# A change to a kernel

A Trainium2 kernel in Tile. Each change is traced through the code before it is run; then its result is given, and at the end why.

## The inputs

From the reference program:

~~~python
D_MODEL = 1024
BATCH = 1
SEQ = 1024
DEPTH = 2
DEC_BATCH = 8
DEC_SEQ = 8
PAST_LEN = 2048
PAGE_SIZE = 128
N_HEADS = 8
HEAD_DIM = 64
ROT_DIM = HEAD_DIM // 4
ROPE_THETA = 500000.0
CONV_WIDTH = 3
D_FF = -(-8 * D_MODEL // (3 * 256)) * 256
Q_BLOCK = 128
LN_EPS = 1e-5
SUBLN_EPS = 1e-5
ALPHA = (2 * DEPTH) ** 0.25
BETA = (8 * DEPTH) ** -0.25
SCALE = HEAD_DIM ** -0.5
ATTN_LAYER = 1
kernel_name = "hybrid_shortconv_diffattn_decoder_step"
_drawn_inputs = setup_inputs
def setup_inputs(seed: int = 0) -> dict:
    key = jax.random.key(seed)
    ks = jax.random.split(key, 24)
    D, F, f32 = D_MODEL, D_FF, jnp.float32
    n_pages = PAST_LEN // PAGE_SIZE
    n_used = DEC_BATCH * n_pages
    n_pool = n_used + max(1, n_used // 4)
    nrm = lambda k, shp: jax.random.normal(k, shp, f32)
    page_table = jax.random.permutation(ks[5], n_pool)[:n_used].astype(jnp.int32).reshape(DEC_BATCH, n_pages)
    return {
        "x_prompt": nrm(ks[0], (BATCH, SEQ, D)),
        "x_sample": nrm(ks[1], (DEC_BATCH, DEC_SEQ, D)),
        "state_conv": nrm(ks[2], (DEC_BATCH, CONV_WIDTH - 1, D)),
        "cache_k": nrm(ks[3], (n_pool, PAGE_SIZE, 2 * N_HEADS, HEAD_DIM)),
        "cache_v": nrm(ks[4], (n_pool, PAGE_SIZE, N_HEADS, 2 * HEAD_DIM)),
        "page_table": page_table,
        "w_conv_in": nrm(ks[6], (D, 3 * D)) * D ** -0.5,
        "w_conv": nrm(ks[7], (CONV_WIDTH, D)) * CONV_WIDTH ** -0.5,
        "w_conv_out": nrm(ks[8], (D, D)) * (D ** -0.5 * BETA),
        "w_qkv": nrm(ks[9], (D, 3 * D)) * D ** -0.5,
        "lambda_q1": nrm(ks[10], (HEAD_DIM,)) * 0.1,
        "lambda_k1": nrm(ks[11], (HEAD_DIM,)) * 0.1,
        "lambda_q2": nrm(ks[12], (HEAD_DIM,)) * 0.1,
        "lambda_k2": nrm(ks[13], (HEAD_DIM,)) * 0.1,
        "subln_g": 1.0 + 0.02 * nrm(ks[14], (2 * HEAD_DIM,)),
        "w_attn_out": nrm(ks[15], (D, D)) * (D ** -0.5 * BETA),
        "ln_mix_g": 1.0 + 0.02 * nrm(ks[16], (DEPTH, D)),
        "ln_mix_b": 0.02 * nrm(ks[17], (DEPTH, D)),
        "w_ffn_in": nrm(ks[18], (DEPTH, D, 2 * F)) * D ** -0.5,
        "w_ffn_out": nrm(ks[19], (DEPTH, F, D)) * (F ** -0.5 * BETA),
        "ln_ffn_g": 1.0 + 0.02 * nrm(ks[20], (DEPTH, D)),
        "ln_ffn_b": 0.02 * nrm(ks[21], (DEPTH, D)),
    }
def setup_inputs(seed=0):
    import zlib
    import numpy as np
    out = dict(_drawn_inputs(seed))
    spreads = {}
    factors = {'lambda_q1': 8.0, 'lambda_q2': 3.509, 'subln_g': 8.0}
    for name, (base, spread) in spreads.items():
        noise = np.random.default_rng([zlib.crc32(name.encode()), seed]).standard_normal(out[name].shape)
        drawn = base * np.exp(spread * noise) if base else spread * noise
        out[name] = __import__('jax').numpy.asarray(drawn.astype(out[name].dtype))
    for name, factor in factors.items():
        out[name] = (out[name] * factor).astype(out[name].dtype)
    return out
~~~

## The kernel

This version passes the check below. Parts that the changes do not touch are left out, as marked.

~~~python
import math
from contextlib import ExitStack
from itertools import chain, cycle
import concourse.bass as bass
import concourse.tile as tile
from concourse import mybir
from concourse._compat import with_exitstack
F32 = mybir.dt.float32
F32R = mybir.dt.float32r
BF16 = mybir.dt.bfloat16
I32 = mybir.dt.int32
AF = mybir.ActivationFunctionType
ALU = mybir.AluOpType
AX = mybir.AxisListType
PSUM = bass.MemoryType.PSUM
P = 128
D = 1024
KT = D // P
NS = 64
NP = 1024
NT = NS + NP
CH = ((0, 364), (364, 362), (726, 362))
TT = (0,) + tuple(NS + P * i for i in range(NP // P))
F = 2816
FT = F // P
NSEQ = 8
DS = 8
NPAGE = 16
NH = 8
NPOOL = 160
SK = NPAGE * P
ALPHA = 4.0 ** 0.25
SCALE = 0.125
EPS = 1e-5
LAM_INIT = 0.8 - 0.6 * math.exp(-0.3)
class Ring:
    def __init__(self, *pools):
        self.pools = cycle(pools)
    def tile(self, *args, **kw):
        return next(self.pools).tile(*args, **kw)
@with_exitstack
def decoder_kernel(ctx: ExitStack, tc: tile.TileContext, i_: dict, o_: dict):
    nc = tc.nc
    PE, ACT, DVE, POOL, SP = nc.tensor, nc.scalar, nc.vector, nc.gpsimd, nc.sync
    cst = ctx.enter_context(tc.tile_pool(name="cst", bufs=1))
    rawp = ctx.enter_context(tc.tile_pool(name="rawp", bufs=3))
    wsp = ctx.enter_context(tc.tile_pool(name="wsp", bufs=9))
    sml = ctx.enter_context(tc.tile_pool(name="sml", bufs=4))
    drp = ctx.enter_context(tc.tile_pool(name="drp", bufs=1, space=bass.MemoryType.DRAM))
    ident = cst.tile([P, P], F32, name="ident")
    xTh = cst.tile([P, KT, NT], F32R, name="xTh")
    xTl = cst.tile([P, KT, NT], F32R, name="xTl")
    mhalf = cst.tile([P, 1], F32, name="mhalf")
    POOL.memset(mhalf, -0.5)
    q_dram = drp.tile([NP, D], F32, name="q_dram")
    x2_dram = drp.tile([NP, D], F32, name="x2_dram")
    s2_dram = drp.tile([P, 512], F32, name="s2_dram")
    pairs = cst.tile([P, P], F32, name="pairs")
    def fv(ap):
        return ap.bitcast(F32)
    def split_to(hi, lo, src, eng=None):
        ACT.copy(hi, src)
        (eng or DVE).tensor_tensor(lo, src, fv(hi), op=ALU.subtract)
    def load_split(src, width=D, eng=None, sub=None, lo_raw=False):
        raw = rawp.tile([P, width], F32, name="raw", tag="raw")
        (eng or SP).dma_start(raw, src)
        hi = wsp.tile([P, width], F32R, name="whi", tag="w")
        lp, tag = (rawp, "raw") if lo_raw else (wsp, "w")
        lo = lp.tile([P, width], F32R, name="wlo", tag=tag)
        split_to(hi, lo, raw, sub)
        return hi, lo, raw
    def passes(ah, al, bh, bl):
        return ((ah, bh), (ah, bl), (al, bh))
    def rstd_of(src, scale, bias):
        t = sml.tile([P, 1], F32, name="rs_t", tag="rs_t")
        n = src.shape[0]
        POOL.tensor_scalar(t[:n], src, scale, bias, op0=ALU.mult, op1=ALU.add)
        r = sml.tile([P, 1], F32, name="rs_r", tag="rs_r")
        POOL.tensor_tensor(r[:n], t[:n], mhalf[:n], op=ALU.pow)
        return r
    def in_type(pin, src, consume, chunks=CH):
        wh, wl, _ = src if isinstance(src, tuple) else load_split(src)
        for c0, cw in chunks:
            ps = pin.tile([P, 512], F32, name="pin", tag="pin")
            for k in range(KT):
                for n, (a, b) in enumerate(passes(wh, wl, xTh, xTl)):
                    PE.matmul(
                        ps[:, :cw], a[:, k * P:(k + 1) * P], b[:, k, c0:c0 + cw],
                        start=(k == 0 and n == 0), stop=(k == KT - 1 and n == 2),
                    )
            consume(c0, cw, ps[:, :cw])
    def residual(a, ps, first, s):
        if first or s is not None:
            kw = {} if s is None else {"accum_out": s}
            DVE.scalar_tensor_tensor(a, a, ALPHA if first else 1.0, ps, op0=ALU.mult, op1=ALU.add, **kw)
        else:
            DVE.tensor_tensor(a, a, ps, op=ALU.add)
    def out_type(pout, st, acts, wts, first, ln=None, at=0):
        last = len(acts) - 1
        def sample():
            ss = sml.tile([P, 1], F32, name="lsms", tag="lsms", bufs=2) if ln else None
            ps = pout.tile([P, 512], F32, name="pouts", tag="pout")
            for j, ((_, _, hs), (_, _, raw)) in enumerate(zip(acts, wts)):
                for half in range(2):
                    PE.matmul(ps[half * NS:half * NS + NS, :], hs, raw[:, half * 512:half * 512 + 512],
                              start=(j == 0), stop=(j == last), skip_group_check=True)
            residual(st["s"], ps, first, ss)
            return ln_sample(pout, st, ss, ln) if ln else iter(())
        for t in range(8):
# ... lines 110 to 112 left out
            s = sml.tile([P, 2], F32, name="lsm", tag="lsm") if ln else None
            for hf in range(2):
                ps = pout.tile([P, 512], F32, name="pout", tag="pout")
# ... lines 116 to 129 left out
    def ln_prompt(st, t, s, ln):
        x = st[t]
        g, b = ln["gb"]
        nmu = sml.tile([P, 1], F32, name="nmu", tag="nmu")
        DVE.tensor_scalar(nmu, s[:, 0:1], s[:, 1:2], -1.0 / D, op0=ALU.add, op1=ALU.mult)
        junk = ln["pool"].tile([P, D], F32, name="junk", tag="gb", bufs=1)
        ss = sml.tile([P, 1], F32, name="lss", tag="lss")
# ... lines 137 to 149 left out
    def ln_sample(pout, st, s, ln):
        x = st["s"]
        gb = rawp.tile([P, 2, 512], F32, name="gbf", tag="raw")
# ... lines 153 to 158 left out
        ps = pout.tile([P, 1], F32, name="pln", tag="pout")
        PE.matmul(ps, pairs, s, start=True, stop=True)
        nmu = sml.tile([P, 1], F32, name="nmus", tag="nmus", bufs=2)
        DVE.tensor_scalar(nmu, ps, -1.0 / D, None, op0=ALU.mult)
        junk = ln["pool"].tile([P, D], F32, name="junk", tag="gb", bufs=1)
        ss = sml.tile([P, 1], F32, name="lsss", tag="lsss", bufs=2)
        ACT.activation(junk[:, :512], x, AF.Square, bias=nmu[:, 0:1], accum_out=ss)
        yield
        ps = pout.tile([P, 1], F32, name="pln", tag="pout")
        PE.matmul(ps, pairs, ss, start=True, stop=True)
        t = sml.tile([P, 1], F32, name="lts", tag="lts", bufs=2)
# ... lines 170 to 177 left out
        if ln["turn"]:
            ps = pout.tile([P, 4, 2, NS], F32, name="ptrs", tag="pout")
# ... lines 180 to 186 left out
    def to_xT(pout, x, t):
        cs = slice(NS + t * P, NS + t * P + P)
        for j in range(2):
            ps = pout.tile([P, 4, P], F32, name="ptr", tag="pout")
            for k in range(4):
                PE.transpose(ps[:, k, :], x[:, (4 * j + k) * P:(4 * j + k + 1) * P], ident)
            hi = xTh[:, 4 * j:4 * j + 4, cs]
            ACT.copy(hi, ps)
            DVE.tensor_tensor(xTl[:, 4 * j:4 * j + 4, cs], ps, fv(hi), op=ALU.subtract)
    def stream(pool, tag):
        st = {t: pool.tile([P, D], F32, name=f"{tag}{t}", tag=f"{tag}{t}") for t in range(8)}
        st["s"] = pool.tile([P, 512], F32, name=f"{tag}s", tag=f"{tag}s")
        return st
    def fold_load(dst, rows):
        for half in range(2):
            SP.dma_start(dst[half * NS:half * NS + NS, :], rows[:, half * 512:half * 512 + 512])
    def fold_store(rows, src):
        for half in range(2):
            SP.dma_start(rows[:, half * 512:half * 512 + 512], src[half * NS:half * NS + NS, :])
    def load_gb(pool, n):
        g = pool.tile([P, D], F32, name="lng", tag="lng")
        b = pool.tile([P, D], F32, name="lnb", tag="lnb")
        SP.dma_start(g, i_["ln_g"][n:n + 1, :].partition_broadcast(P))
        SP.dma_start(b, i_["ln_b"][n:n + 1, :].partition_broadcast(P))
        return g, b
    xsT = cst.tile([P, KT, NS], F32, name="xsT")
    with tc.tile_pool(name="accp", bufs=1) as accp, \
         ExitStack() as conv_stack, \
         tc.tile_pool(name="pout0", bufs=4, space=PSUM) as pout, \
         tc.tile_pool(name="pin0", bufs=4, space=PSUM) as pin:
        hp = conv_stack.enter_context(tc.tile_pool(name="hp", bufs=6, reuse_waits="tile"))
        tp = conv_stack.enter_context(tc.tile_pool(name="tp", bufs=1, reuse_waits="tile"))
        st = stream(accp, "acc")
        taps = accp.tile([P, KT, 3], F32, name="taps")
        stT = accp.tile([P, KT, NSEQ, 2], F32, name="stT")
        cpT = accp.tile([P, KT, 2], F32, name="cpT")
        csT = accp.tile([P, KT, NSEQ, 2], F32, name="csT")
        w1 = [rawp.tile([P, D], F32, name="raw", tag="raw"),
              wsp.tile([P, D], F32R, name="whi", tag="w"), wsp.tile([P, D], F32R, name="wlo", tag="w")]
        def first_half(n):
            cs = slice(n * 512, n * 512 + 512)
            ACT.dma_start(w1[0][:, cs], i_["wci"][1][:, cs])
            split_to(w1[1][:, cs], w1[2][:, cs], w1[0][:, cs])
        first = {1: (w1[1], w1[2], None)}
        off = 0
        for ci, (c0, cw) in enumerate(CH):
            for j in range(KT // 2):
                xr = hp.tile([P, 2, cw], F32, name="xr", tag="h")
                SP.dma_start(xr, i_["xT"][:, off:off + 2 * cw].rearrange("p (k t) -> p k t", k=2))
                off += 2 * cw
                if ci == 0 and j % 2 == 0:
                    first_half(j // 2)
                split_to(xTh[:, 2 * j:2 * j + 2, c0:c0 + cw], xTl[:, 2 * j:2 * j + 2, c0:c0 + cw], xr)
            if ci < 2:
                first[2 - 2 * ci] = load_split(i_["wci"][2 - 2 * ci])
        SP.dma_start(ident, i_["ident"])
        SP.dma_start(pairs, i_["pairs"])
        SP.dma_start(taps, i_["taps"])
        SP.dma_start(stT, i_["stT"])
        def conv_feature(f):
            gb = tp.tile([P, NT], F32, name="gb", tag="gb", bufs=1)
            gc = tp.tile([P, NT], F32, name="gc", tag="gc", bufs=1)
            u = tp.tile([P, 80 + 2 + NP], F32, name="u", tag="u", bufs=1)
# ... lines 250 to 252 left out
            def put_gb(c0, cw, ps):
                ACT.copy(gb[:, c0:c0 + cw], ps)
            def put_gc(c0, cw, ps):
                ACT.copy(gc[:, c0:c0 + cw], ps)
            def put_u(c0, cw, ps):
                s = 0
                if c0 == 0:
                    DVE.tensor_tensor(
                        us[:, :, 2:], ps[:, 0:NS].rearrange("p (q s) -> p q s", s=DS),
                        gc[:, 0:NS].rearrange("p (q s) -> p q s", s=DS), op=ALU.mult)
                    s = NS
                DVE.tensor_tensor(
                    u[:, 82 + c0 + s - NS:82 + c0 + cw - NS], ps[:, s:], gc[:, c0 + s:c0 + cw], op=ALU.mult)
            puts = ((1, put_gc), (2, put_u), (0, put_gb))
            for chunk in CH if f == 0 else (None,):
                for m, put in puts:
                    in_type(pin, first[m] if f == 0 else i_["wci"][3 * f + m], put, (chunk,) if chunk else CH)
            POOL.tensor_copy(cpT[:, f, :], u[:, 80 + NP:82 + NP])
            POOL.tensor_copy(csT[:, f, :, :], us[:, :, DS:])
            z = gc
            zs = z[:, 0:NS].rearrange("p (q s) -> p q s", s=DS)
            for a in range(3):
# ... lines 275 to 277 left out
                if a == 0:
                    DVE.tensor_scalar(zs, sa, tap, None, op0=ALU.mult)
                    DVE.tensor_scalar(z[:, NS:], pa, tap, None, op0=ALU.mult)
                else:
                    DVE.scalar_tensor_tensor(zs, sa, tap, zs, op0=ALU.mult, op1=ALU.add)
                    DVE.scalar_tensor_tensor(z[:, NS:], pa, tap, z[:, NS:], op0=ALU.mult, op1=ALU.add)
            DVE.tensor_tensor(z, z, gb, op=ALU.mult)
            zh = hp.tile([P, NT], F32R, name="zh", tag="h")
            zl = hp.tile([P, NT], F32R, name="zl", tag="h")
            split_to(zh, zl, z)
            zf = hp.tile([P, NS], F32, name="zf", tag="hs", bufs=5)
            POOL.tensor_copy(zf, z[:, 0:NS])
            return zh, zl, zf
        def run_chunks(pout, st, sizes, feat, wout, ln, early=None):
# ... lines 292 to 294 left out
            for f in range(n):
                pend.append((f, feat(f)))
                if f == 1 and early is not None:
                    early()
                if f == n - 1 or len(pend) == sizes[0] + 1 and len(sizes) > 1:
                    m = sizes.pop(0)
                    now, pend = pend[:m], pend[m:]
                    wts = [load_split(wout[q]) for q, _ in now]
                    out_type(pout, st, [h for _, h in now], wts, now[0][0] == 0, ln if f == n - 1 else None)
        def load_x():
            fold_load(st["s"], i_["xn"][0:NS, :])
            for t in range(8):
                SP.dma_start(st[t], i_["xn"][NS + t * P:NS + t * P + P, :])
        def norm(n, pool, gpool, turn, keep=None, keeps=lambda x: None):
            return {"n": n, "gb": load_gb(gpool, n), "pool": pool, "turn": turn, "keep": keep, "keeps": keeps}
        run_chunks(pout, st, (2, 2, 1, 3), conv_feature, i_["wco"], norm(0, tp, accp, True), load_x)
        POOL.dma_start(o_["conv_p"], cpT)
        POOL.dma_start(o_["conv_s"], csT)
        def ffn(layer, pin, pout, hp, tp, st, ln):
            def feature(f):
                sg = tp.tile([P, NT], F32, name="sg", tag="gb", bufs=1)
                hh = hp.tile([P, NT], F32R, name="hh", tag="h")
                hl = hp.tile([P, NT], F32R, name="hl", tag="h")
                hs = hp.tile([P, NS], F32, name="hs", tag="hs", bufs=5)
                def put_g(c0, cw, ps):
                    ACT.activation(sg[:, c0:c0 + cw], ps, AF.Silu)
                def put_u(c0, cw, ps):
                    cs = slice(c0, c0 + cw)
                    hf = tp.tile([P, 364], F32, name="hf", tag="hf")
                    DVE.tensor_tensor(hf[:, :cw], ps, sg[:, cs], op=ALU.mult)
                    split_to(hh[:, cs], hl[:, cs], hf[:, :cw])
                    if c0 == 0:
                        POOL.tensor_copy(hs, hf[:, 0:NS])
                in_type(pin, i_["wfi"][layer, 2 * f], put_g)
                in_type(pin, i_["wfi"][layer, 2 * f + 1], put_u)
                return hh, hl, hs
            run_chunks(pout, st, (2,) * 9 + (4,), feature, i_["wfo"][layer], ln)
        conv_stack.close()
        with tc.tile_pool(name="hf0", bufs=8, reuse_waits="tile") as hp, \
             tc.tile_pool(name="tf0", bufs=2, reuse_waits="tile") as tp:
            ffn(0, pin, pout, hp, tp, st,
                norm(1, tp, accp, "f32", x2_dram, lambda x: SP.dma_start(s2_dram, x)))
    with tc.tile_pool(name="kvp", bufs=1, reuse_waits="tile") as kvp, \
         tc.tile_pool(name="ap", bufs=1, reuse_waits="tile") as ap, \
         tc.tile_pool(name="ap2", bufs=2, reuse_waits="tile") as ap2, \
         tc.tile_pool(name="psb", bufs=2, space=PSUM) as psb, \
         tc.tile_pool(name="pss", bufs=1, space=PSUM) as pss, \
         tc.tile_pool(name="pso", bufs=1, space=PSUM) as pso, \
         tc.tile_pool(name="ps2", bufs=2, space=PSUM) as ps2, \
         tc.manual_schedule(engines={mybir.EngineType.SP}):
        kv_slot = cycle(range(6))
        def kv_tile(name, shape, dtype=F32):
            return kvp.tile(shape, dtype, name=name, tag=f"kv{next(kv_slot)}")
        w0 = [load_split(i_["wqkv"][0, kh].rearrange("p k c -> p (k c)"), eng=POOL, lo_raw=kh == 0) for kh in range(2)]
        idb = ap2.tile([P, P], BF16, name="idb", bufs=1)
        cmask = ap2.tile([P, P], BF16, name="cmask", bufs=1)
        smask = ap.tile([P, 120], F32, name="smask")
        sel = ap.tile([P, 4], F32, name="sel")
        cmb = ap.tile([P, NS], F32, name="cmb")
        ropp = ap2.tile([P, 2, 8, 16], F32, name="ropp", bufs=1)
        rops = ap.tile([P, 2, 16], F32, name="rops")
        gs = ap2.tile([P, 1], F32, name="gs", bufs=1)
        lam6 = ap2.tile([P, 6, 64], F32, name="lam6", tag="pr", bufs=4)
        lamt = lam6[:, 0:4, :]
        ptab = ap.tile([1, NSEQ * NPAGE], I32, name="ptab")
        nlam = ap2.tile([P, 1], F32, name="nlam", bufs=1)
        lsum = ap.tile([P, 2], F32, name="lsum")
        lex = ap.tile([P, 2], F32, name="lex")
        lpr = lam6[:, 4:6, :]
        ccA = ap.tile([P, 2], F32, name="ccA")
        def constants():
            for tl, nm in ((idb, "idb"), (cmask, "cmask"), (smask, "smask"), (sel, "sel"), (cmb, "cmb"),
                           (ropp, "ropp"), (rops, "rops"), (ptab, "ptab")):
                SP.dma_start(tl, i_[nm])
            SP.dma_start(gs, i_["subg"])
            SP.dma_start(lamt, i_["lam"].partition_broadcast(P))
            DVE.tensor_scalar(gs, gs, 1.0 - LAM_INIT, None, op0=ALU.mult)
            DVE.tensor_tensor(lpr, lamt[:, 0:4:2, :], lamt[:, 1:4:2, :], op=ALU.mult)
            DVE.tensor_reduce(lsum, lpr, axis=AX.X, op=ALU.add)
            ACT.activation(lex, lsum, AF.Exp)
            DVE.tensor_tensor(nlam, lex[:, 1:2], lex[:, 0:1], op=ALU.subtract)
            DVE.tensor_scalar(nlam, nlam, LAM_INIT, None, op0=ALU.subtract)
            DVE.scalar_tensor_tensor(ccA, sel[:, 2:4], nlam[:, 0:1], sel[:, 0:2], op0=ALU.mult, op1=ALU.add)
        def rope(dst, cos, sin):
            n = dst.shape[1]
            x12 = dst[..., 0:16]
            ta = ap2.tile([P, 8, 16], F32, name="ropa", tag="ropa", bufs=1)
            tb = ap2.tile([P, 8, 16], F32, name="ropb", tag="ropb", bufs=1)
            va, vb = ta[:, :n, :], tb[:, :n, :]
            DVE.tensor_tensor(va, x12, cos, op=ALU.mult)
            DVE.tensor_tensor(vb[..., 0:8], dst[..., 8:16], sin[..., 0:8], op=ALU.mult)
            DVE.tensor_tensor(vb[..., 8:16], dst[..., 0:8], sin[..., 8:16], op=ALU.mult)
            DVE.tensor_tensor(x12, va, vb, op=ALU.add)
        vs = ap.tile([P, 512], F32, name="vs")
        qT = ap.tile([P, 4, P], F32, name="qT")
        kTs = ap.tile([P, 4, P], F32, name="kTs")
        qpads = [ap.tile([P, NH, 32], F32, name=f"qpad{n}", tag=f"qpad{n}") for n in range(2)]
        for qp in qpads:
            POOL.memset(qp, 0.0)
        def turn_qk(ty, nat):
            ps = pss.tile([P, 4, P], F32, name="pst", tag="ps")
            for j in range(4):
                PE.transpose(ps[:, j, :], nat[:, j * P:(j + 1) * P], ident)
            ACT.activation((qT, kTs)[ty], ps, AF.Copy, scale=(SCALE, 1.0)[ty])
        def sample_projections():
            pend = None
            for ty in range(3):
                psq = pso.tile([P, 512], F32, name="psq", tag="po")
                for pr in range(2):
                    for kh in range(2):
                        raws = []
                        for half in range(2):
                            raw = kv_tile("raws", [P, 4, 256])
                            SP.dma_start(raw, i_["wqkv"][3 * (2 * half + pr) + ty, kh])
                            raws.append(raw)
                        for k in range(4):
                            for half in range(2):
                                PE.matmul(
                                    psq[half * NS:half * NS + NS, pr * 256:pr * 256 + 256],
                                    xsT[:, 4 * kh + k, :], raws[half][:, k, :],
                                    start=(kh == 0 and k == 0), stop=(kh == 1 and k == 3),
                                    skip_group_check=True)
                        if pend is not None:
                            turn_qk(*pend)
# ... lines 419 to 421 left out
                nat = vs if ty == 2 else ap2.tile([P, 512], F32, name="snat", tag="pr", bufs=4)
# ... lines 423 to 432 left out
        def sample_attention():
            regs = {}
            def page(name, seq, p):
                if (seq, p) not in regs:
                    g4 = 4 * (p // 4)
                    base = seq * NPAGE + g4
                    _, rs = nc.values_load_multi_w_load_instructions(
                        ptab[0:1, base:base + 4], engines=[mybir.EngineType.SP],
                        min_val=0, max_val=NPOOL - 1)
                    for n in range(4):
                        regs[(seq, g4 + n)] = rs[n]
                r = regs.pop((seq, p))
                t = kv_tile(f"{name}pg", [P, NH, P])
                src = i_["ck" if name == "k" else "cv"]
                SP.dma_start(t.rearrange("p h d -> p (h d)"),
                             src[bass.ds(r, 1)].rearrange("a p f -> (a p) f"))
                return t
            def prep(seq):
                qp = qpads[seq % 2]
                q5 = qT.rearrange("p j (f q s) -> p j f q s", f=2, q=NSEQ)
                for j in range(4):
                    for c in range(2):
                        cp = slice(c * 64, c * 64 + 64)
                        o0 = (j % 2) * 16 + c * 8
                        POOL.tensor_copy(qp[cp, j:j + 5:4, o0:o0 + 8], q5[cp, j, :, seq, :])
                S = ap.tile([P, SK + NS], F32, name="S", tag="S", bufs=1)
                mx = sml.tile([P, 5], F32, name="smx", tag="smx", bufs=2)
                return qp, S, mx
            def keys(st, seq, g4, n, ps):
                qp, S, mx = st
                kp = page("k", seq, 4 * g4 + n)
                for h2 in range(2):
                    for t in range(4):
                        PE.matmul(ps[32 * t:32 * t + 32, n, :], qp[:, 2 * t + h2, :], kp[:, 2 * t + h2, :],
                                  start=(h2 == 0), stop=(h2 == 1), skip_group_check=True)
                if n == 3:
                    DVE.tensor_reduce(mx[:, g4:g4 + 1], ps, axis=AX.XY, op=ALU.max)
                    ACT.copy(S[:, g4 * 512:g4 * 512 + 512], ps.rearrange("p a b -> p (a b)"))
            def fresh(st, seq):
                qp, S, mx = st
                ps = psb.tile([P, 512], F32, name="psN", tag="pb")
                for h2 in range(2):
                    for t in range(4):
                        h = 2 * t + h2
                        PE.matmul(ps[32 * t:32 * t + 32, 0:NS], qp[:, h, :],
                                  kTs[:, h % 4, (h // 4) * NS:(h // 4) * NS + NS],
                                  start=(h2 == 0), stop=(h2 == 1), skip_group_check=True)
                DVE.tensor_tensor(S[:, SK:], ps[:, 0:NS], smask[:, 56 - 8 * seq:120 - 8 * seq], op=ALU.add)
                DVE.tensor_reduce(mx[:, 4:5], S[:, SK:], axis=AX.X, op=ALU.max)
            def softmax(st, seq):
                qp, S, mx = st
                nm = sml.tile([P, 1], F32, name="snm", tag="snm", bufs=2)
                DVE.tensor_reduce(nm, mx, axis=AX.X, op=ALU.max, negate=True)
                l5 = sml.tile([P, 5], F32, name="sl5", tag="sl5", bufs=2)
                for g4 in range(5):
                    Sg = S[:, g4 * 512:min(g4 * 512 + 512, SK + NS)]
                    ACT.activation(Sg, Sg, AF.Exp, bias=nm[:, 0:1], accum_out=l5[:, g4:g4 + 1])
                    if g4 == 1 or g4 == 3:
                        yield
                l = sml.tile([P, 1], F32, name="sl", tag="sl", bufs=2)
                DVE.tensor_reduce(l, l5, axis=AX.X, op=ALU.add)
                rl = sml.tile([P, 1], F32, name="srl", tag="srl", bufs=2)
                DVE.reciprocal(rl, l)
                cf = sml.tile([P, 2], F32, name="scf", tag="scf", bufs=2)
                DVE.tensor_scalar(cf, ccA, rl[:, 0:1], None, op0=ALU.mult)
                PT = ap.tile([P, NPAGE, P], F32, name="PT", tag="PT", bufs=1)
                PN = ap.tile([P, P], F32, name="PN", tag="PN", bufs=1)
                S2 = ap2.tile([P, 2, NS], F32, name="S2", tag="S2", bufs=1)
# ... lines 501 to 503 left out
            def turn(sv, g4):
                S, S2, PT, PN, cf = sv
                if g4 < 4:
                    ps = psb.tile([P, 4, P], F32, name="psT", tag="pb")
                    for n in range(4):
                        c0 = (4 * g4 + n) * P
                        PE.transpose(ps[:, n, :], S[:, c0:c0 + P], ident)
                    (ACT.copy if g4 % 2 else DVE.tensor_copy)(PT[:, 4 * g4:4 * g4 + 4, :], ps)
                else:
                    ps = psb.tile([P, P], F32, name="psTN", tag="pb")
                    PE.transpose(ps, S2.rearrange("p a k -> p (a k)"), ident)
                    ACT.copy(PN, ps)
            def weigh(sv, seq, p, O):
                PT = sv[2]
                vp = page("v", seq, p)
                for t in range(4):
                    PE.matmul(O[32 * t:32 * t + 32, :], PT[:, p, 32 * t:32 * t + 32],
                              vp[:, 2 * t:2 * t + 2, :].rearrange("p h d -> p (h d)"),
                              start=(p == 0), stop=False, skip_group_check=True)
            def gather(sv, O):
                PN, cf = sv[3], sv[4]
                for t in range(4):
                    hs = slice((t // 2) * NS, (t // 2) * NS + NS)
                    PE.matmul(O[32 * t:32 * t + 32, :], PN[hs, 32 * t:32 * t + 32],
                              vs[hs, (t % 2) * 256:(t % 2) * 256 + 256],
                              start=False, stop=True, skip_group_check=True)
                os_ = ap2.tile([P, P], F32, name="osel", tag="osel", bufs=1)
                DVE.tensor_scalar(os_, O[:, 0:P], cf[:, 0:1], None, op0=ALU.mult)
                DVE.scalar_tensor_tensor(os_, O[:, P:], cf[:, 1:2], os_, op0=ALU.mult, op1=ALU.add)
                return os_
            def combine(os_):
                ps = psb.tile([NS, P], F32, name="psC", tag="pb")
                PE.matmul(ps, cmb, os_, start=True, stop=True)
                sq = ap2.tile([P, P], F32, name="sq", tag="sq", bufs=1)
                ss = sml.tile([P, 1], F32, name="sss", tag="sss", bufs=2)
                ACT.activation(sq[:NS], ps, AF.Square, accum_out=ss[:NS])
                on = ap2.tile([P, P], F32, name="son", tag="osel", bufs=1)
                ACT.copy(on[:NS], ps)
                return on, rstd_of(ss[:NS], 1.0 / P, EPS)
            def emit(onr, seq):
                on, r = onr
                POOL.tensor_scalar(on[:NS], on[:NS], r[:NS, 0:1], None, op0=ALU.mult)
                pt = psb.tile([P, NH, DS], F32, name="psOT", tag="pb")
                PE.transpose(pt.rearrange("p h s -> p (h s)"), on[:NS], ident[:NS, :NS])
                DVE.tensor_scalar(xsT[:, :, seq * DS:seq * DS + DS], pt, gs[:, 0:1], None, op0=ALU.mult)
            VLAG = 2
            st, sv, O, os_, on, ps = {}, {}, {}, {}, {}, None
            for g in range((NSEQ + 1) * NPAGE + VLAG + 6):
                seq, p = divmod(g, NPAGE)
                if 1 <= seq <= NSEQ and p < 2:
                    next(soft)
                if 1 <= seq <= NSEQ and 2 <= p <= 4:
                    for g4 in ((0, 1), (2, 3), (4,))[p - 2]:
                        turn(sv[seq - 1], g4)
                vseq, vp = divmod(g - NPAGE - VLAG, NPAGE)
                if 0 <= vseq < NSEQ:
                    if vp == 0:
                        O[vseq] = pso.tile([P, 256], F32, name="psO", tag="po")
# ... lines 562 to 564 left out
                if seq < NSEQ:
                    if p == 0:
                        st[seq] = prep(seq)
                    if p % 4 == 0:
                        ps = pss.tile([P, 4, P], F32, name="psS", tag="ps")
# ... lines 570 to 572 left out
                    if p == NPAGE - 1:
                        soft = softmax(st[seq], seq)
                        next(soft)
                if vseq >= 1 and vp == 1:
                    on[vseq - 1] = combine(os_[vseq - 1])
                if vseq >= 1 and vp == 4:
                    emit(on[vseq - 1], vseq - 1)
                yield
        samp = chain(sample_projections(), sample_attention())
        credit = [0.0]
        def step(x):
            credit[0] += x
            while credit[0] >= 1.0:
                credit[0] -= 1.0
                next(samp, None)
        RATE3 = 0.76
        with tc.manual_schedule(engines={mybir.EngineType.PE}):
            for pr in range(4):
                for ty, dst in enumerate((q_dram, o_["k_p"], o_["v_p"])):
                    his, los = [], []
                    for kh in range(2):
                        hi, lo, _ = w0[kh] if pr == ty == 0 else load_split(
                        i_["wqkv"][3 * pr + ty, kh].rearrange("p k c -> p (k c)"), eng=POOL)
                        his.append(hi)
                        los.append(lo)
                    for tg in range(2):
                        nat = ap2.tile([P, 4, 256], F32, name="nat", tag="pr", bufs=4)
                        first = pr == ty == tg == 0
                        ps = [None] * 4
                        for kh, t in [(kh, t) for kh in range(2) for t in range(4)] if first else [(None, t) for t in range(4)]:
                            t0 = TT[1 + 4 * tg + t]
                            if t % 2 == 0 and not kh:
                                ps[t] = ps[t + 1] = ps2.tile([P, 2, 512], F32, name="psqkv", tag="s2")
                            for k in range(KT) if kh is None else range(4 * kh, 4 * kh + 4):
                                cs = slice((k % 4) * 256, (k % 4) * 256 + 256)
                                for n, (a, b_) in enumerate(passes(xTh, xTl, his[k // 4], los[k // 4])):
                                    PE.matmul(ps[t][:, t % 2, :256], a[:, k, t0:t0 + P], b_[:, cs],
                                              start=(k == 0 and n == 0), stop=(k == KT - 1 and n == 2),
                                              skip_group_check=True)
                            if kh == 0:
                                continue
                            if t % 2:
                                ACT.copy(nat[:, t - 1:t + 1, :], ps[t][:, :, :256])
                            if first and t == 1:
                                constants()
                            if not first:
                                step(1 if pr == 0 and ty < 2 else RATE3)
                        if ty < 2:
                            for t in range(4):
                                rope(nat[:, t, :].rearrange("p (h d) -> p h d", d=64),
                                     ropp[:, 0, 4 * tg + t:4 * tg + t + 1, :].broadcast_to([P, 4, 16]),
                                     ropp[:, 1, 4 * tg + t:4 * tg + t + 1, :].broadcast_to([P, 4, 16]))
                        rows = slice(tg * 512, tg * 512 + 512)
                        cols = slice(pr * 256, pr * 256 + 256)
                        POOL.dma_start(dst[rows, cols].rearrange("(t p) c -> p t c", p=P), nat)
        def head_load(h):
            cols = slice(h * P, h * P + P)
            out = []
            for src, nm in ((q_dram, "qn"), (o_["k_p"], "kn"), (o_["v_p"], "vn")):
                t = (rawp if nm != "vn" else ap2).tile([P, KT, P], F32, name=nm, tag="raw" if nm != "vn" else "vn")
                POOL.dma_start(t, src[:, cols].rearrange("(t p) c -> p t c", p=P))
                out.append(t)
            return out
        def head_turn(nat):
            out = []
            for t, sc in zip(nat[:2], (SCALE, 1.0)):
                th = wsp.tile([P, KT, P], F32R, name="qth", tag="w")
                tl = wsp.tile([P, KT, P], F32R, name="qtl", tag="w")
                out.append((th, tl))
                for j in range(2):
                    ps = psb.tile([P, 4, P], F32, name="pstr", tag="pb")
                    for k in range(4):
                        PE.transpose(ps[:, k, :], t[:, 4 * j + k, :], ident)
                    js = slice(4 * j, 4 * j + 4)
                    ACT.activation(th[:, js, :], ps, AF.Copy, scale=sc)
                    DVE.scalar_tensor_tensor(tl[:, js, :], ps, sc, fv(th[:, js, :]), op0=ALU.mult, op1=ALU.subtract)
                    yield out
        def scores(q, k, i):
            n = (i + 1) * P
            nb = 1 if n <= 512 else 2
            w = n // nb
            kf = [x.rearrange("p t c -> p (t c)") for x in k]
            nms = sml.tile([P, 2], F32, name="pnm", tag="pnm")
            l = sml.tile([P, 2], F32, name="pl", tag="pl")
            Ps = []
            ps = pt = None
            svs = []
            for c in range(2):
                if nb == 2 or c == 0:
                    ps = ps2.tile([P, 2, 512], F32, name="psS2", tag="s2")
                    pt = ap2.tile([P, NP], F32, name="pexp", tag="pr", bufs=4)
                svs.append(ps[:, :, :w] if nb == 2 else ps[:, c:c + 1, :w])
                Ps.append((svs[c], pt[:, :n] if nb == 2 else pt[:, c * 512:c * 512 + n]))
            for bk in range(nb):
                for m, (a, b_) in enumerate(passes(q[0], q[1], kf[0], kf[1])):
                    for c in range(2):
                        cp = slice(c * 64, c * 64 + 64)
                        PE.matmul(svs[c][:, bk, :], a[cp, i, :], b_[cp, bk * w:bk * w + w],
                                  start=(m == 0), stop=(m == 2), skip_group_check=True)
            for c in range(2):
                PE.matmul(svs[c][:, nb - 1, w - P:w], idb, cmask, start=False, stop=True, skip_group_check=True)
                if nb == 2:
                    DVE.tensor_reduce(nms[:, c:c + 1], svs[c], axis=AX.XY, op=ALU.max, negate=True)
                elif c == 1:
                    DVE.tensor_reduce(nms, ps[:, :, :w], axis=AX.X, op=ALU.max, negate=True)
                step(RATE4)
            for c in range(2):
                sv, pv = Ps[c]
                ACT.activation(pv.rearrange("p (b w) -> p b w", b=nb), sv, AF.Exp,
                               bias=nms[:, c:c + 1], accum_out=l[:, c:c + 1])
            ls, Ps = l, [p_ for _, p_ in Ps]
            rl = sml.tile([P, 2], F32, name="prl", tag="prl")
            DVE.reciprocal(rl, ls)
            r1 = rl[:, 0:1]
            rr = sml.tile([P, 1], F32, name="prr", tag="prr")
            DVE.scalar_tensor_tensor(rr, ls[:, 0:1], rl[:, 1:2], nlam, op0=ALU.mult, op1=ALU.mult)
            DVE.scalar_tensor_tensor(Ps[0], Ps[1], rr[:, 0:1], Ps[0], op0=ALU.mult, op1=ALU.add)
            return r1, Ps[0]
        def mixed(h, i, r1, A, vn, ost):
            aT = ap2.tile([P, KT, P], F32, name="aT", tag="aT", bufs=1)
            for g4 in range(0, i + 1, 4):
                m = min(4, i + 1 - g4)
                ps = psb.tile([P, 4, P], F32, name="psaT", tag="pb")
                for k in range(m):
                    PE.transpose(ps[:, k, :], A[:, (g4 + k) * P:(g4 + k + 1) * P], ident)
                (ACT.copy if g4 == 0 else DVE.tensor_copy)(aT[:, g4:g4 + m, :], ps[:, :m, :])
            return h, i, r1, aT, vn, ost
        def values(h, i, r1, aT, vn, ost):
            po = psb.tile([P, P], F32, name="pso", tag="pb")
            for k in range(i + 1):
                PE.matmul(po, aT[:, k, :], vn[:, k, :], start=(k == 0), stop=(k == i))
            m = i % 4
            sq = ap2.tile([P, P], F32, name="sq", tag="sq", bufs=1)
            DVE.tensor_copy(ost[0][:, m, :], po)
            ACT.activation(sq, ost[0][:, m, :], AF.Square, scale=r1, accum_out=ost[1][:, m:m + 1])
            POOL.tensor_copy(ost[1][:, 4 + m:5 + m], r1)
            if m == 3:
                on, sr = ost
                r = sml.tile([P, 4], F32, name="prs", tag="prs")
                POOL.tensor_scalar(r, sr[:, 0:4], 1.0 / P, EPS, op0=ALU.mult, op1=ALU.add)
                POOL.tensor_tensor(r, r, mhalf[:, 0:1].broadcast_to([P, 4]), op=ALU.pow)
                POOL.tensor_tensor(r, r, sr[:, 4:8], op=ALU.mult)
                for k in range(4):
                    POOL.tensor_scalar(on[:, k, :], on[:, k, :], r[:, k:k + 1], None, op0=ALU.mult)
                return h, i, on
        def place(h, i, on):
            ps = psb.tile([P, 4, P], F32, name="psoT", tag="pb")
            for k in range(4):
                PE.transpose(ps[:, k, :], on[:, k, :], ident)
            cs = slice(NS + i // 4 * 512, NS + i // 4 * 512 + 512)
            pv = ps.rearrange("p a b -> p (a b)")
            ACT.activation(xTh[:, h, cs], pv, AF.Copy, scale=gs[:, 0:1])
            DVE.scalar_tensor_tensor(xTl[:, h, cs], pv, gs[:, 0:1], fv(xTh[:, h, cs]), op0=ALU.mult, op1=ALU.subtract)
        RATE4 = 0.72
        todo, late = [], [None] * 3
        nat = head_load(0)
        for turned in head_turn(nat):
            pass
        for h in range(NH):
            (q, k), vn = turned, nat[2]
            if h + 1 < NH:
                nat = head_load(h + 1)
                turn = head_turn(nat)
            for n in range(8):
                i = (n + 4) % 8
                if n % 4 == 0:
                    ost = (ap2.tile([P, 4, P], F32, name="ost", tag="ost", bufs=2),
                           ap2.tile([P, 8], F32, name="osr", tag="osr", bufs=3))
                m = mixed(*todo.pop(0)) if len(todo) == 2 else None
                todo.append((h, i, *scores(q, k, i), vn, ost))
                late.append(values(*m) if m else None)
                done = late.pop(0)
                if done:
                    place(*done)
                if n >= 4 and h + 1 < NH:
                    turned = next(turn)
        for x in todo:
            m = mixed(*x)
            late.append(values(*m))
        for done in late:
            if done:
                place(*done)
        step(200)
    with tc.tile_pool(name="accq", bufs=1, reuse_waits="tile") as accp, \
         tc.tile_pool(name="hq", bufs=8, reuse_waits="tile") as hp, \
         tc.tile_pool(name="tq", bufs=2, reuse_waits="tile") as tp, \
         tc.tile_pool(name="pin1", bufs=2, space=PSUM, reuse_waits="tile") as pin_a, \
         tc.tile_pool(name="pout1", bufs=2, space=PSUM, reuse_waits="tile") as pout_a, \
         tc.tile_pool(name="pout2", bufs=2, space=PSUM, reuse_waits="tile") as pout_b, \
         tc.tile_pool(name="pin2", bufs=2, space=PSUM, reuse_waits="tile") as pin_b:
        pin = Ring(pin_a, pin_a, pin_b, pin_b)
        pout = Ring(pout_a, pout_a, pout_b, pout_b)
        st = stream(accp, "acq")
        SP.dma_start(st["s"], s2_dram)
        for t in range(8):
            SP.dma_start(st[t], x2_dram[t * P:t * P + P, :])
        for q, heads in enumerate((range(0, 2), range(2, 4), range(4, 8))):
            wts = [load_split(i_["wao"][h]) for h in heads]
            out_type(pout if q else pout_a, st, [(xTh[:, h, :], xTl[:, h, :], xsT[:, h, :]) for h in heads], wts, q == 0,
                     norm(2, tp, accp, True) if q == 2 else None, 4 if q == 0 else 0)
        ffn(1, pin, pout, hp, tp, st, norm(3, tp, accp, False, o_["y_p"], lambda x: fold_store(o_["y_s"], x)))
_OUTS = {
    "y_p": (NP, D), "y_s": (NS, D), "conv_p": (P, KT, 2), "k_p": (NP, D), "v_p": (NP, D),
    "conv_s": (P, KT, NSEQ, 2), "k_s": (NS, D), "v_s": (NS, D),
}
def _layout(inp):
# ... lines 779 to 790 left out
    def in_tiles(w, groups):
        n = w.shape[1] // groups // P
        return c(w.reshape(KT, P, groups, n, P).transpose(3, 2, 1, 0, 4).reshape(n * groups, P, KT * P))
# ... lines 794 to 803 left out
    a["ptab"] = c(g["page_table"].reshape(1, -1))
    a["ck"] = c(g["cache_k"].reshape(NPOOL, P, NH, P).transpose(0, 3, 2, 1).reshape(NPOOL, P, D))
    a["cv"] = c(g["cache_v"].reshape(NPOOL, P, D))
    f32 = np.float32
    a["ident"] = np.eye(P, dtype=f32)
    a["pairs"] = np.tile(np.eye(NS, dtype=f32), (2, 2))
    a["idb"] = np.eye(P).astype(ml_dtypes.bfloat16)
    qi, ki = np.arange(P)[:, None], np.arange(P)[None, :]
    a["cmask"] = np.where(ki <= qi, 0.0, -1e30).astype(ml_dtypes.bfloat16)
    r = np.arange(P)
    h2, cc, s = (r // 16) % 2, (r // 8) % 2, r % 8
    j = np.arange(120)[None, :] - 56
    a["smask"] = np.where((j >= 0) & (j <= s[:, None]), 0.0, -1e30).astype(f32)
    a["sel"] = np.stack([(h2 == 0) & (cc == 0), (h2 == 1) & (cc == 0),
                         (h2 == 0) & (cc == 1), (h2 == 1) & (cc == 1)], 1).astype(f32)
    m = (2 * (r // 32) + h2) * DS + s
    a["cmb"] = (m[:, None] == np.arange(NS)[None, :]).astype(f32)
    inv = np.power(f32(500000.0), (-np.arange(0, 16, 2, dtype=f32) / f32(16)).astype(f32)).astype(f32)
    def table(pos):
        ang = (pos.astype(f32)[:, None] * inv[None, :]).astype(f32)
        co, si = np.cos(ang).astype(f32), np.sin(ang).astype(f32)
        return np.concatenate([co, co], 1), np.concatenate([-si, si], 1)
# ... lines 826 to 830 left out
def kernel(**inputs):
# ... lines 832 to 834 left out
    arrays = _layout(inputs)
    nc = bacc.Bacc("TRN2", target_bir_lowering=False, num_devices=1)
    ins = {k: nc.dram_tensor(k, v.shape, mybir.dt.from_np(v.dtype), kind="ExternalInput").ap()
           for k, v in arrays.items()}
    outs = {k: nc.dram_tensor(k, s, F32, kind="ExternalOutput").ap() for k, s in _OUTS.items()}
    with tile.TileContext(nc) as tc:
        decoder_kernel(tc, ins, outs)
    r = run_bass_kernel_spmd(nc, [arrays], core_ids=[0]).results[0]
    c = np.ascontiguousarray
    return (
        r["y_p"].reshape(1, NP, D),
        r["y_s"].reshape(NSEQ, DS, D),
        c(r["conv_p"].transpose(2, 1, 0)).reshape(1, 2, D),
        r["k_p"].reshape(1, NP, 2 * NH, 64),
        r["v_p"].reshape(1, NP, NH, P),
        c(r["conv_s"].transpose(2, 3, 1, 0)).reshape(NSEQ, 2, D),
        r["k_s"].reshape(NSEQ, DS, 2 * NH, 64),
        r["v_s"].reshape(NSEQ, DS, NH, P),
    )
~~~

## The check

Each version is built for the chip and then run in the instruction-level simulator with its race detector on. The run must end, and the outputs must be finite and agree with the reference within bounds. A version can fail by a data race, a semaphore race, a deadlock, NaN or inf, wrong values, a read of memory that it has not written, or a refusal by the build. The simulator fills memory that was never written with NaN and refuses most reads of bytes that still belong to an earlier tile. Tile gives a tile its slot at its first write; tiles of one tag take their slots in the order in which the code first writes them, while other ready work may be reordered; a deadlock over slots is found when the kernel is built.

## Change 1, to the kernel above

~~~diff
--- before.py
+++ after.py
@@ -669,13 +669,16 @@
                         cp = slice(c * 64, c * 64 + 64)
                         PE.matmul(svs[c][:, bk, :], a[cp, i, :], b_[cp, bk * w:bk * w + w],
                                   start=(m == 0), stop=(m == 2), skip_group_check=True)
+            for c, r in ((0, 0), (1, 1), (0, 1), (1, 0)):
+                rp = slice(r * 64, r * 64 + 64)
+                PE.matmul(svs[c][:, nb - 1, w - P:w], idb[rp, :], cmask[rp, :], start=False, stop=(c != r),
+                          skip_group_check=True)
             for c in range(2):
-                PE.matmul(svs[c][:, nb - 1, w - P:w], idb, cmask, start=False, stop=True, skip_group_check=True)
                 if nb == 2:
                     DVE.tensor_reduce(nms[:, c:c + 1], svs[c], axis=AX.XY, op=ALU.max, negate=True)
                 elif c == 1:
                     DVE.tensor_reduce(nms, ps[:, :, :w], axis=AX.X, op=ALU.max, negate=True)
-                step(RATE4)
+            step(2 * RATE4)
             for c in range(2):
                 sv, pv = Ps[c]
                 ACT.activation(pv.rearrange("p (b w) -> p b w", b=nb), sv, AF.Exp,
@@ -724,7 +727,7 @@
             ACT.activation(xTh[:, h, cs], pv, AF.Copy, scale=gs[:, 0:1])
             DVE.scalar_tensor_tensor(xTl[:, h, cs], pv, gs[:, 0:1], fv(xTh[:, h, cs]), op0=ALU.mult, op1=ALU.subtract)
         RATE4 = 0.72
-        todo, late = [], [None] * 3
+        todo, late, m = [], [None] * 3, None
         nat = head_load(0)
         for turned in head_turn(nat):
             pass
@@ -738,14 +741,16 @@
                 if n % 4 == 0:
                     ost = (ap2.tile([P, 4, P], F32, name="ost", tag="ost", bufs=2),
                            ap2.tile([P, 8], F32, name="osr", tag="osr", bufs=3))
-                m = mixed(*todo.pop(0)) if len(todo) == 2 else None
-                todo.append((h, i, *scores(q, k, i), vn, ost))
-                late.append(values(*m) if m else None)
-                done = late.pop(0)
-                if done:
-                    place(*done)
-                if n >= 4 and h + 1 < NH:
-                    turned = next(turn)
+                with tc.manual_schedule(engines={mybir.EngineType.PE}):
+                    todo.append((h, i, *scores(q, k, i), vn, ost))
+                    late.append(values(*m) if m else None)
+                    done = late.pop(0)
+                    if done:
+                        place(*done)
+                    if n >= 4 and h + 1 < NH:
+                        turned = next(turn)
+                    m = mixed(*todo.pop(0)) if len(todo) == 3 else None
+        late.append(values(*m))
         for x in todo:
             m = mixed(*x)
             late.append(values(*m))
~~~

### Trace

**Step 1. The hunks.**
- Hunk 1a, `scores`: the K=128 mask matmul per `c` becomes four K=64 matmuls, `idb[rp, :]` against `cmask[rp, :]`, in order (c,r) = (0,0), (1,1), (0,1), (1,0). They write `svs[c][:, nb-1, w-P:w]` in `ps2`, tag `s2`.
- Hunk 1b: two `step(RATE4)` calls become one `step(2 * RATE4)` after both reduces.
- Hunk 2: `m` starts as `None`.
- Hunk 3: the loop body enters a PE `manual_schedule`. The order is now `scores`, `values` of the previous `m`, `place`, `next(turn)`, `mixed` at `len(todo) == 3`. One `values(*m)` follows the loop. Tags touched include `pr` (4 slots), `aT` (1), `pb` (2), `vn` (2), `ost` (2), `osr` (3), `prl` (4), `s2` (2), `po` (1), `ps` (1).

**Step 2. Mask values.** `idb` is the identity, so `idb[rp, :].T @ cmask[rp, :]` gives `cmask` rows `rp` on output partitions `rp` and zero on the rest. Each `c` receives r=0 and r=1, which sum to the whole mask. All four have `start=False` on columns whose bits the score matmuls set, so they add. `stop=(c != r)` marks the last write per `c`. Both operands are bf16 in SBUF and start at the same partition, 0 or 64. The sum is right and the operands are legal.

**Step 3. Banks of the score and mask matmuls.** An `s2` tile is `[P, 2, 512]` fp32, two banks.
- i=0..3 (`nb=1`, w=128..512): c=0 uses bank 0 and c=1 uses bank 1 of one tile.
- i=4..7 (`nb=2`, w=320, 384, 448, 512): each `c` has its own tile, and the mask goes to the second bank.

Call c=0's masked bank A and c=1's masked bank B. The score matmuls read `a[cp, i, :]` with `cp` 64 rows wide, so rows 0-63 write A and rows 64-127 write B. Each bank has a single row tile writing it.

**Step 4. PE sequence after the change**, first trip (h=0, i=4, bk=1):
1. score m=2, c=0: rows 0-63 into A.
2. score m=2, c=1: rows 64-127 into B.
3. mask (0,0): rows 0-63 into A, columns 192:320.
4. mask (1,1): rows 64-127 into B.
5. mask (0,1): rows 64-127 into A, columns 192:320.
6. mask (1,0): rows 0-63 into B.

Items 3 and 5 write the same bytes of A, on all 128 partitions, from different row tiles. Items 4 and 6 do the same in B. Item 5 also meets item 1, and item 6 meets item 2.

**Step 5. Does anything order item 3 before item 5?** The Trainium skill (TensorE: Matmul & The Clock Gate) states that matmuls start and end in program order, and also that matmuls on different row groups run concurrently, a few nanoseconds apart. Order of ends therefore does not mean item 3 has ended before item 5 starts.

The Trainium skill (PSUM — Partial Sum Buffer) states that different row tiles may not access one bank at the same time, that software must synchronise them, and that such writes raise a collision error. Tile gives two TensorE instructions queue order only.

Item 4 stands between them. It occupies rows 64-127, so item 5 follows it in that tile. Item 4 is not tied to item 3's tile, and no printed line adds a semaphore wait. Item 6 follows item 3 in its own tile and nothing ties it to item 4's completion. The spacing gives a timing margin and no guarantee. The old mask matmul used the full array, not a second 64-row tile. The hazard recurs in all 64 calls to `scores`, starting with the first.

**Step 6. Pipeline by hand**, trip t = 8h+n.
- t=0, 1: `todo` grows to 2, `m=None`.
- t=2: `todo` reaches 3, `mixed(0)`.
- t=3: `scores(3)`, `values(0)`, `mixed(1)`.
- Middle trip t: `scores(t)`, `values(t-3)`, `mixed(t-2)`.
- t=63: `values(60)`, `mixed(61)`; then `values(61)` after the loop, and the tail handles 62 and 63.

Every item passes through `mixed` and `values` once. `late` still delays `place` by three trips, and the tail drains it.

**Step 7. Slots.**
- `aT`: `values(t-3)` reads it before `mixed(t-2)` writes the next tile.
- `pr`: i runs 4,5,6,7,0,1,2,3, taking 2,2,2,2,1,1,1,1 tiles. The first tile of an item is read by the `mixed` transposes; the second dies at the combining DVE op in `scores`. At t=2 the tiles are numbers 5 and 6, with item 0's and item 1's first tiles live. Item 0's second tile is free, so tile 5 fits. Tile 6 takes item 1's second slot once its DVE op ends. The peak is two held plus two new, which is 4. The old code had only one held in program order, so this is tighter but still fits a free pool. Sample `snat` tiles belong to partly omitted lines.
- `s2`: freed by the Exp activations. These need a `pr` slot, whose freeing `mixed(t-3)` was issued on trip t-1, ahead of `scores(t)` on PE.
- `ost`: group g is first written on trip 4g+3 and placed on trip 4g+9. Group g+2 is first written on trip 4g+11, which is later.
- `prl`: `r1` of item t is read on trip t+3, and the slot is needed again on trip t+4.
- `vn`: the load for head h+1 needs head h-1's slot, freed by `values` on trip 8h+2. Its DMA is issued from POOL before trip 8h. POOL work for head h-1 runs later in code, but POOL is not manually scheduled, and in the old code the freeing `values` came on trip 8h+1 with the same shape of dependence. Ready POOL work may be reordered, so no cycle is forced.
- `pb`: each tile is read by ACT or DVE directly after its PE writes.

No slot cycle follows from the printed lines.

**Step 8. `step(2 * RATE4)`.** The credit per call is still 1.44, so the sample stream advances identically; only its position moves. It now falls inside the PE manual block. The lines that read `psO` and call `weigh` and `keys` are left out, so `po` and `ps` lifetimes across yields cannot be settled. How separate manual blocks chain to each other is builder behaviour, and the verdict does not rest on it.

**Step 9. First reads.** `idb` and `cmask` are loaded by `constants()` in the QKV phase, before any `scores`. `m` is set at t=63 because `todo` holds 3 items there.

**Step 10. Weighing.** Values, operands and slot counts close. The fault that stays open is steps 4 and 5: two row tiles write one PSUM bank and quadrant with only queue order between them, in the first `scores` call and every later one. A deadlock under the manual PE order is possible but was not found, and would show at build time. The chance of a pass rests on the intervening matmul counting as sufficient separation. The forecast is a PSUM bank conflict reported as a data race.

Verdict before the run: it fails with a data race (chance of passing: 33 in 100).

### Result

The version failed with a data race.

~~~text
PsumBankConflict: PSUM bank conflict (core 0): PE WRITE(psS2_14422) and the earlier PE WRITE(psS2_14422) both use PSUM bank 5, partitions 0-31, and nothing orders them: the earlier instruction is PE instruction #9717 and engine PE is only synchronized with PE instructions through #9703. PSUM collision: two Tensor Engine matmuls from different row tiles (stationary operands at SBUF partitions 0 and 64, tiling mode 64x128) write the same PSUM bank quadrant (partitions 0-127 and 0-127) without ordering. The PE array runs different row tiles of one tiling mode concurrently; on trn2 this is NRT error 1004 (PSUM_COLLISION) at 4 or more fp32 columns per matmul and silently wrong sums at 1-2 columns.
Prior Instruction I-14438 :  PE Matmult out=[dt.float32@psS2_14422_set+704:[[1024, 128], [1, 128]]] in=[dt.bfloat16@cmask_9063_set:[[128, 64], [1, 128]], dt.bfloat16@idb_9062_set:[[128, 64], [1, 128]]] start_tensor_calc=False stop_tensor_calc=False tile_size=(64, 128) tile_position=(0, 0) ldweights=False 
Current Instruction I-14440 :  PE Matmult out=[dt.float32@psS2_14422_set+704:[[1024, 128], [1, 128]]] in=[dt.bfloat16@cmask_9063_set+8192:[[128, 64], [1, 128]], dt.bfloat16@idb_9062_set+8192:[[128, 64], [1, 128]]] start_tensor_calc=False stop_tensor_calc=True tile_size=(64, 128) tile_position=(64, 0) ldweights=False  update:S[PE_49]+=15
~~~

## Trying a fix

Steps 4 and 5 found it: I-14438 is item 3 and I-14440 item 5, writing `psS2_14422` in bank 5 from stationary partitions 0 and 64, ordered only through #9703. One full-array mask matmul per bank supplies both halves and removes the second row tile.

~~~diff
--- before.py
+++ after.py
@@ -670,8 +670,6 @@
                         PE.matmul(svs[c][:, bk, :], a[cp, i, :], b_[cp, bk * w:bk * w + w],
                                   start=(m == 0), stop=(m == 2), skip_group_check=True)
-            for c, r in ((0, 0), (1, 1), (0, 1), (1, 0)):
-                rp = slice(r * 64, r * 64 + 64)
-                PE.matmul(svs[c][:, nb - 1, w - P:w], idb[rp, :], cmask[rp, :], start=False, stop=(c != r),
-                          skip_group_check=True)
+            for c in range(2):
+                PE.matmul(svs[c][:, nb - 1, w - P:w], idb, cmask, start=False, stop=True, skip_group_check=True)
             for c in range(2):
                 if nb == 2:
~~~

Each bank is now written by one 64-row score tile and then a full-array mask, the pairing that passed before the change. Both masks still precede the reduces, and the joined step and PE order stay. No tile is added; `pr` still peaks at 4. The main risk is a slot deadlock or sample-stream fault under the PE block, previously hidden behind this conflict and partly dependent on left-out lines. Chance of passing: 78 in 100.

The patched version passed the check.

The run confirms that the race is gone, though the patched version was not run on a chip. The patch cures the fault and gives up the split into K=64 masks. The forecast's "Each bank" is too wide: `svs[c][:, nb - 1, w - P:w]` masks only the second bank when `nb` is 2. The loop reorder and the joined `step` passed together; neither was tested alone. The forecast was also wrong that a slot deadlock could have been hidden behind the conflict: it is found when the kernel is built, and the failing version had been built.

## Why change 1 failed

The rule comes from the message and from the Trainium skill, "PSUM — Partial Sum Buffer", which agree: different row tiles of one tiling mode must not write one bank and quadrant without synchronization. The original mask matmul was safe because it used all 128 rows and was not a second 64-row tile.

The same page reports error 1004 on trn2 at 4 or more fp32 columns; these writes have 128, but whether this pair, with item 4 between, overlaps on the chip is not shown (not run there).

The trace in hindsight. Steps 4 and 5 decided it. The result settles step 10's doubt: the intervening matmul (1,1) does not count as ordering. Step 8 and the `snat` remark in step 7 rested on left-out lines, and the `vn` argument leaned on scheduler freedom. Step 8 is wrong that the lines that read `psO` are left out: `gather`, which reads it as `O`, is printed, and only its call is left out. The possible deadlock named in step 10 did not occur: the failing version was built and simulated, and the patched version passes with the PE `manual_schedule` loop unchanged. Step 4's pairing of item 6 against item 4 was not reported; the patch removes it too.

To carry over. When a K=128 matmul is split into K=64 matmuls, list for each PSUM bank the start partitions of the stationary operands that write it. Two row tiles of one tiling mode writing one bank and quadrant need synchronization, and the 64-row matmul issued between them here did not give it.
